# A change to a kernel

A Trainium2 kernel in Tile for eight cores. Each change is traced through the code before it is run; then its result is given, and at the end why.

## The reference

~~~python
import jax, jax.numpy as jnp
from jax import lax
import numpy as np
D_MODEL = 1024
BATCH = 1
SEQ = 2048
DEPTH = 1
D_MIX = D_MODEL
D_LRU = D_MIX // 2
LRU_HEADS = 8
LRU_HEAD_DIM = D_LRU // LRU_HEADS
LRU_CONV = 4
LRU_C = 8.0
D_POOL = D_MIX - D_LRU
POOL_WINDOWS = (2, 4, 8, 16)
POOL_GROUPS = len(POOL_WINDOWS)
POOL_GROUP_DIM = D_POOL // POOL_GROUPS
D_IN = 2 * D_LRU + D_POOL
D_FF = 3 * D_MODEL
FFN_CONV = 3
D_PLE = 256
EPS = 1e-6
kernel_name = 'hybrid_rglru_pool_block'
def rms_norm(x, g):
    xf = x.astype(jnp.float32)
    y = xf * lax.rsqrt(jnp.mean(xf * xf, axis=-1, keepdims=True) + EPS)
    return (y * g.astype(jnp.float32)).astype(x.dtype)
def causal_dwconv(x, w, b):
    k, c = w.shape
    y = lax.conv_general_dilated(x, w[:, None, :].astype(x.dtype), window_strides=(1,),
                                 padding=[(k - 1, 0)],
                                 dimension_numbers=('NWC', 'WIO', 'NWC'),
                                 feature_group_count=c)
    return y + b.astype(x.dtype)
def _lin_rec_combine(c1, c2):
    a1, b1 = c1
    a2, b2 = c2
    return a1 * a2, a2 * b1 + b2
def rg_lru(x, w_a, b_a, w_x, b_x, lam):
    bsz, s, _ = x.shape
    xf = x.astype(jnp.float32)
    xh = xf.reshape(bsz, s, LRU_HEADS, LRU_HEAD_DIM)
    r = jax.nn.sigmoid(jnp.einsum('bshi,hij->bshj', xh, w_a.astype(jnp.float32)).reshape(bsz, s, D_LRU) + b_a.astype(jnp.float32))
    i = jax.nn.sigmoid(jnp.einsum('bshi,hij->bshj', xh, w_x.astype(jnp.float32)).reshape(bsz, s, D_LRU) + b_x.astype(jnp.float32))
    log_a = -LRU_C * r * jax.nn.softplus(-lam.astype(jnp.float32))
    a = jnp.exp(log_a)
    mult = jnp.sqrt(-jnp.expm1(2.0 * log_a))
    _, h = lax.associative_scan(_lin_rec_combine, (a, mult * (i * xf)), axis=1)
    return h.astype(x.dtype)
def multiscale_pool(x, w_pool, b_pool, pool_scale):
    bsz, s, _ = x.shape
    xg = x.astype(jnp.float32).reshape(bsz, s, POOL_GROUPS, POOL_GROUP_DIM)
    cs = jnp.cumsum(xg, axis=1)
    count = jnp.arange(1, s + 1, dtype=jnp.float32)[None, :, None]
    outs = []
    for g, w in enumerate(POOL_WINDOWS):
        c = cs[:, :, g]
        lag = jnp.pad(c, ((0, 0), (w, 0), (0, 0)))[:, :s]
        mean = (c - lag) / jnp.minimum(count, float(w))
        outs.append(mean - xg[:, :, g])
    pooled = jnp.stack(outs, axis=2)
    y = jnp.einsum('bsgc,gcd->bsgd', pooled, w_pool.astype(jnp.float32)).reshape(bsz, s, D_POOL)
    y = (y + b_pool.astype(jnp.float32)) * pool_scale.astype(jnp.float32)
    return y.astype(x.dtype)
def setup_float32(seed: int = 0) -> dict:
    key = jax.random.key(0)
    ks = jax.random.split(key, 26)
    f32 = jnp.float32
    def nrm(k, shape, fan_in):
        return jax.random.normal(k, shape, f32) * (fan_in ** -0.5)
    def gain(k, shape):
        return 1.0 + 0.05 * jax.random.normal(k, shape, f32)
    def small(k, shape):
        return 0.02 * jax.random.normal(k, shape, f32)
    a_target = jax.random.uniform(ks[9], (DEPTH, D_LRU), f32, 0.9, 0.999)
    base = a_target ** (1.0 / LRU_C)
    lam = jnp.log(base) - jnp.log1p(-base)
    return {
        'x': jax.random.normal(ks[0], (BATCH, SEQ, D_MODEL), f32),
        'p': jax.random.normal(ks[1], (DEPTH, BATCH, SEQ, D_PLE), f32),
        'g_mix': gain(ks[2], (DEPTH, D_MODEL)),
        'w_in': nrm(ks[3], (DEPTH, D_MODEL, D_IN), D_MODEL),
        'w_conv_lru': nrm(ks[4], (DEPTH, LRU_CONV, D_LRU), LRU_CONV),
        'b_conv_lru': small(ks[5], (DEPTH, D_LRU)),
        'w_a': nrm(ks[6], (DEPTH, LRU_HEADS, LRU_HEAD_DIM, LRU_HEAD_DIM), LRU_HEAD_DIM),
        'b_a': small(ks[7], (DEPTH, D_LRU)),
        'w_x': nrm(ks[8], (DEPTH, LRU_HEADS, LRU_HEAD_DIM, LRU_HEAD_DIM), LRU_HEAD_DIM),
        'b_x': small(ks[10], (DEPTH, D_LRU)),
        'lam': lam,
        'w_pool': nrm(ks[11], (DEPTH, POOL_GROUPS, POOL_GROUP_DIM, POOL_GROUP_DIM), POOL_GROUP_DIM),
        'b_pool': small(ks[12], (DEPTH, D_POOL)),
        'pool_scale': gain(ks[13], (DEPTH, D_POOL)),
        'w_out': nrm(ks[14], (DEPTH, D_MIX, D_MODEL), D_MIX),
        'g_ffn': gain(ks[15], (DEPTH, D_MODEL)),
        'w_up': nrm(ks[16], (DEPTH, D_MODEL, 2 * D_FF), D_MODEL),
        'w_conv_ffn': nrm(ks[17], (DEPTH, FFN_CONV, 2 * D_FF), FFN_CONV),
        'b_conv_ffn': small(ks[18], (DEPTH, 2 * D_FF)),
        'w_down': nrm(ks[19], (DEPTH, D_FF, D_MODEL), D_FF),
        'g_ple': gain(ks[20], (DEPTH, D_MODEL)),
        'w_ple_gate': nrm(ks[21], (DEPTH, D_MODEL, D_MODEL), D_MODEL),
        'b_ple_gate': small(ks[22], (DEPTH, D_MODEL)),
        'w_ple_proj': nrm(ks[23], (DEPTH, D_PLE, D_MODEL), D_PLE),
        'g_final': gain(ks[24], (D_MODEL,)),
    }
def reference_float32(x, p, g_mix, w_in, w_conv_lru, b_conv_lru, w_a, b_a, w_x, b_x, lam,
              w_pool, b_pool, pool_scale, w_out, g_ffn, w_up, w_conv_ffn, b_conv_ffn,
              w_down, g_ple, w_ple_gate, b_ple_gate, w_ple_proj, g_final):
    h = x
    for i in range(DEPTH):
        u = rms_norm(h, g_mix[i])
        z = u @ w_in[i]
        z_lru = z[..., :D_LRU]
        z_gate = z[..., D_LRU:2 * D_LRU]
        z_pool = z[..., 2 * D_LRU:]
        xc = causal_dwconv(z_lru, w_conv_lru[i], b_conv_lru[i])
        y_lru = rg_lru(xc, w_a[i], b_a[i], w_x[i], b_x[i], lam[i]) * jax.nn.gelu(z_gate)
        y_pool = multiscale_pool(z_pool, w_pool[i], b_pool[i], pool_scale[i])
        h = h + jnp.concatenate([y_lru, y_pool], axis=-1) @ w_out[i]
        v = rms_norm(h, g_ffn[i])
        up = causal_dwconv(v @ w_up[i], w_conv_ffn[i], b_conv_ffn[i])
        gate = up[..., :D_FF]
        val = up[..., D_FF:]
        h = h + (jax.nn.gelu(gate) * val) @ w_down[i]
        q = rms_norm(h, g_ple[i])
        h = h + jax.nn.sigmoid(q @ w_ple_gate[i] + b_ple_gate[i]) * (p[i] @ w_ple_proj[i])
    return rms_norm(h, g_final)
_drawn_inputs = setup_float32
def setup_float32(seed=0):
    import zlib
    import numpy as np
    out = dict(_drawn_inputs(seed))
    spreads = {}
    factors = {'b_a': 36.713,
     'b_x': 28.019,
     'b_pool': 4.837,
     'b_conv_ffn': 4.577,
     'g_ple': 8.0,
     'b_ple_gate': 47.963}
    for name, (base, spread) in spreads.items():
        noise = np.random.default_rng([zlib.crc32(name.encode()), seed]).standard_normal(out[name].shape)
        drawn = base * np.exp(spread * noise) if base else spread * noise
        out[name] = __import__('jax').numpy.asarray(drawn.astype(out[name].dtype))
    for name, factor in factors.items():
        out[name] = (out[name] * factor).astype(out[name].dtype)
    return out
def setup_inputs():
    return {k: jnp.asarray(v).astype(jnp.bfloat16) for k, v in setup_float32(0).items()}
def reference(**inputs):
    out = reference_float32(**{k: v.astype(jnp.float32) for k, v in inputs.items()})
    return jax.tree.map(lambda v: v.astype(jnp.bfloat16), out)
~~~

## The kernel

This version passes the check below. Lines that stand in the diff are not repeated here, as marked.

~~~python
from contextlib import ExitStack
import numpy as np
from concourse import bass, mybir
from concourse.libnrt import (PhysicalAddress, get_dma_mask_from_physical,
                              logical_to_physical_core_id)
from concourse.masks import make_identity
AF = mybir.ActivationFunctionType
ALU = mybir.AluOpType
F32 = mybir.dt.float32
BF16 = mybir.dt.bfloat16
ET = mybir.EngineType
ALL = ("core_a", "core_b", "hbm")
P = 128
D = 1024
T = 256
HF = 2
J = T + HF
HX = 18
NX = T + HX
W = 512
KD = D // P
FF = 3072
NP = FF // P
EPS = 1e-6
GROUPS = [list(range(8))]
WINDOWS = (2, 4, 8, 16)
def input_shard_spec():
    return {"p": (None, None, ALL, None)}
def _core_tables():
    t = np.zeros((8, 64 + 64 + 80), np.float32)
    for c in range(8):
        t[c, 0] = 1.0 if c > 0 else 0.0
        m = np.array([1.0 if r < c else 0.0 for r in range(8)], np.float32)
        t[c, 8:40] = np.tile(m, 4)
        t[c, 40:72] = np.tile(1.0 - m, 4)
        for g, w in enumerate(WINDOWS):
            for j in range(HX):
                tok = c * T - HF + j
                t[c, 80 + g * HX + j] = w / min(max(tok, 0) + 1, w)
    return t
def kernel(tc, ins, outs):
    nc = tc.nc
    out = outs[0]
    x = ins["x"]
    act = nc.scalar.activation
    dve = nc.vector
    pool = nc.gpsimd
    mm = nc.tensor.matmul
    pid = nc.sync.partition_id()
    tab_np = _core_tables()
    NT = tab_np.shape[1]
    tab_d = nc.inline_tensor(tab_np, name="core_tab")
    with ExitStack() as es:
# ... lines 54 to 63 stand in the diff
            for h in range(parts):
                nc.sync.dma_start(
                    out=t[:, :, h * n:(h + 1) * n],
# ... lines 67 to 129 stand in the diff
        junk = mx.tile([P, D], BF16, name="junk")
        junk2 = mx.tile([P, D], BF16, name="junk2", tag="j2")
# ... lines 132 to 145 stand in the diff
            for h in range(2):
                k = 2 * kk + h
                sl = slice(k * P, (k + 1) * P)
                mm(pt_[:, h, HX:HX + P], xo[:, 0, sl], dgr[:, 0, :], start=True, stop=True,
# ... lines 150 to 205 stand in the diff
        zl = mx.tile([P, 4, NL], BF16, name="zl")
        xcb = mx.tile([P, 4, J], BF16, name="xcb")
        tg = mx.tile([P, 4, 2, J], F32, name="tg")
        vv = mx.tile([P, 4, J], F32, name="vv")
        vs = mx.tile([P, 4], F32, name="vs")
        av = mx.tile([P, 4, J], F32, name="av")
        a2 = mx.tile([P, 4, J], F32, name="a2")
        tt = mx.tile([P, 4, J], F32, name="tt", tag="tt")
        hh = mx.tile([P, 4, J], F32, name="hh")
        pp = mx.tile([P, 4, J], F32, name="pp")
        zp = mx.tile([P, 4, NZ], BF16, name="zp")
# ... lines 217 to 228 stand in the diff
                c = 2 * pr + h
                for k in range(4):
# ... lines 231 to 279 stand in the diff
            cc.remote_dma_broadcast_einops(
# ... lines 281 to 345 stand in the diff
        ch = mx.tile([P, 4, 8], F32, name="ch")
        co = mx.tile([P, 4, 8], F32, name="co")
        ev = every[:].rearrange("p r (c t) -> p t c r", t=2)
        flat = lambda t: t.rearrange("p c r -> p (c r)")
        mk = tab[:, 8:40].rearrange("p (c r) -> p c r", r=8)
        dve.tensor_tensor(ca[:], ev[:, 0], mk, ALU.mult)
        dve.tensor_tensor(ch[:], ev[:, 1], mk, ALU.mult)
        dve.tensor_tensor(flat(ca[:]), flat(ca[:]), tab[:, 40:72], ALU.add)
        dve.memset(ca[:, :, 0:1], 0.0)
        dve.tensor_tensor_scan(flat(co[:]), flat(ca[:]), flat(ch[:]), 0.0, ALU.mult, ALU.add)
# ... lines 356 to 361 stand in the diff
        sq = mx.tile([P, KD, J], BF16, name="sq", tag="dgc")
        hps = []
# ... lines 364 to 405 stand in the diff
        def fbias(i):
            return cf1[:, 48 + i:49 + i]
        mxs.close()
        fp = es.enter_context(tc.sbuf_pool(name="fp", bufs=1, reuse_waits="tile"))
        hF = fp.tile([P, NP, T], BF16, name="hF")
        w_up, w_down = ins["w_up"][0], ins["w_down"][0]
        bg_bc = cst.tile([P, D], BF16, name="bg_bc")
# ... lines 413 to 427 stand in the diff
                wg = wchunk(w_up, i // 4, "wg")
                wv_ = wchunk(w_up, 6 + i // 4, "wv")
                t = wd.tile([P, 4, D], BF16, name="wdn", tag="wdn")
# ... lines 431 to 441 stand in the diff
                t = fp.tile([P, T], F32, name="t", tag=f"t{half}", bufs=3)
                act(t[:], u[:, 2:2 + T], AF.Identity, scale=tap(2, ti), bias=fbias(ti))
                for k in (1, 0):
                    dve.scalar_tensor_tensor(t[:], u[:, k:k + T], tap(k, ti), t[:], ALU.mult, ALU.add)
                tl.append(t)
            act(tl[0][:], tl[0][:], AF.Gelu_apprx_tanh)
            dve.tensor_tensor(hF[:, i, :], tl[0][:], tl[1][:], ALU.mult)
# ... lines 449 to 454 stand in the diff
        nc.sync.dma_start(out=gf_bc[:], in_=ins["g_final"][None, :].partition_broadcast(P))
        for k in range(KD):
            for c in range(2):
                pool.tensor_scalar(wple[c][:, k, :], wple[c][:, k, :], cb_("g_ple", k), 1.0, ALU.mult, ALU.mult)
        for s_ in range(4):
            og.append(wp.tile([P, KD, W], BF16, name=f"og{s_}", tag="w"))
        st2 = fp.tile([P, 2, 16], F32, name="st2")
        ple = {}
        def norm_col(a, src, dst):
            lo, n = src
            t = st2[:, a, 14:15]
# ... lines 466 to 495 stand in the diff
            gp = ple[a, "gp"]
            nsub = D // width
            for j in range(nsub):
                lo = j * width
# ... lines 500 to 507 stand in the diff
                mm(h2, ident[:], lt[:, :width], start=False, stop=True, skip_group_check=True)
                act(jk[:, :width], h2, AF.Square, scale=1.0 / 32, accum_out=st2[:, a, 5 + j:6 + j])
# ... lines 510 to 519 stand in the diff
            s_ = 2 * a + n
            dst = og[s_]
            for arm in tc.SwitchCoreId([ET.Pool], n=128):
                r = arm.logical % 8
                phys = [logical_to_physical_core_id(arm.logical - r + q_, arm.node_id_4, trn_type="TRN2")
                        for q_ in range(8)]
                pa = PhysicalAddress.from_phys(phys[0], node_id=arm.node_id_4)
                cc.remote_dma(dst[:, r, :], fo[:], remote_sem=cc.sems[s_],
                              dma_engine_mask=get_dma_mask_from_physical(phys[r], phys[0]),
                              pid=pa.pnc, routing_id=pa.rid)
                if r == 0:
                    total = sum(get_dma_mask_from_physical(f, phys[0]).bit_count() for f in phys)
                    cc.wait_inc(cc.sems[s_], total, acquire=[dst[:]])
            view = out[0].rearrange("(r a p) f -> a p r f", r=8, a=2)[a][:, :, n * W:(n + 1) * W]
            with tc.If(pid == 0):
                nc.sync.dma_start(out=view, in_=dst[:])
        with tc.collective(replica_groups=GROUPS, shared_outs=[t[:] for t in og], sems=4) as cc:
            for i in range(NP - LAG, NP):
                for n in range(2):
                    down(0, i, n * W, W)
            for n in range(2):
                ple_part(0, n, n * W, W)
            norm_col(0, (0, 2), 4)
            for i in range(8):
                down(1, i, 0, W)
            ple_tr(0, 0, D)
            for i in range(8, NP):
                down(1, i, 0, W)
            ple_mm(0, range(KD))
            ple_part(1, 0, 0, W)
            for i in range(NP):
                down(1, i, W, 256)
            ple_out(0, W, cc)
            ple_tr(1, 0, W)
            ple_part(1, 1, W, 256)
            for i in range(12):
                down(1, i, W + 256, 256)
            ple_tr(1, W, 256)
            for i in range(12, NP):
                down(1, i, W + 256, 256)
            ple_part(1, 2, W + 256, 256)
            ple_mm(1, range(6))
            ple_tr(1, W + 256, 256)
            ple_mm(1, range(6, KD))
            norm_col(1, (0, 3), 4)
            ple_out(1, 256, cc)
~~~

## The check

Each version is built for the chip and then run in the instruction-level simulator with its race detector on. The run must end, and the outputs must be finite and agree with the reference within bounds. A version can fail by a data race, a semaphore race, a deadlock, NaN or inf, wrong values, a read of memory that it has not written, or a refusal by the build. The simulator fills memory that was never written with NaN and refuses most reads of bytes that still belong to an earlier tile. Tile gives a tile its slot at its first write; tiles of one tag take their slots in the order in which the code first writes them, while other ready work may be reordered; a deadlock over slots is found when the kernel is built.

## Change 1, to the kernel above

~~~diff
--- before.py
+++ after.py
@@ -54,10 +54,12 @@
         cst = es.enter_context(tc.sbuf_pool(name="cst", bufs=1))
         wp = es.enter_context(tc.sbuf_pool(name="wp", bufs=7))
         wd = es.enter_context(tc.sbuf_pool(name="wd", bufs=6))
-        ps = es.enter_context(tc.psum_pool(name="ps", bufs=4))
         es.enter_context(tc.manual_schedule(engines={ET.PE}))
+        front = ExitStack()
+        psa = front.enter_context(tc.psum_pool(name="psa", bufs=4))
+        front.enter_context(tc.manual_schedule(engines={ET.Activation, ET.DVE, ET.Pool}))
         def bank2(name, dt=F32):
-            return ps.tile([P, 2, W if dt == F32 else 2 * W], dt, name=name, tag="bk")
+            return psa.tile([P, 2, W if dt == F32 else 2 * W], dt, name=name, tag="bk2")
         def wchunk(src2d, c, name, parts=1):
             t = wp.tile([P, KD, W], BF16, name=name, tag="w")
             n = W // parts
@@ -67,63 +69,72 @@
                     in_=src2d[:, c * W + h * n:c * W + (h + 1) * n].rearrange("(k p) f -> p k f", p=P))
             return t
         xo = cst.tile([P, 2, D], BF16, name="xo")
-        xh = cst.tile([HX, D], BF16, name="xh")
+        xh = cst.tile([P, D], BF16, name="xh")
         tab = cst.tile([P, NT], F32, name="tab")
+        wab = cst.tile([P, 2, 4, P], BF16, name="wab")
+        stA = cst.tile([P, P], BF16, name="stA")
+        stB = cst.tile([P, P], BF16, name="stB")
+        warm = cst.tile([P, W], BF16, name="warm")
+        dve.memset(warm[:], 0.0)
+        dve.memset(stA[:], 0.0)
+        dve.memset(xh[:], 0.0)
+        dve.memset(wab[:], 0.0)
+        ident = cst.tile([P, P], BF16, name="ident")
+        make_identity(nc, ident[:])
         for a in range(2):
             nc.sync.dma_start(out=xo[:, a, :], in_=x[0, bass.ds(pid * T + a * P, P), :])
         hoff = (pid + 7) % 8 * T + (T - HX)
-        nc.sync.dma_start(out=xh[:], in_=x[0, bass.ds(hoff, HX), :])
+        nc.sync.dma_start(out=xh[:HX], in_=x[0, bass.ds(hoff, HX), :])
         w_in = ins["w_in"][0]
         w_lru = wchunk(w_in, 0, "w_lru", 2)
         nc.sync.dma_start(
             out=tab[:], in_=tab_d[bass.ds(pid, 1), :].partition_broadcast(P))
-        def rows_of(eng, names, nm):
-            aps = [(k, ins[k][0].rearrange("k c -> (k c)") if len(ins[k].shape) == 3 else ins[k][0])
-                   for k in names]
-            n = sum(ap.shape[0] for _, ap in aps) // P
-            t = cst.tile([n, P], BF16, name=nm)
+        def rows_of(eng, names, t):
             r, at = 0, {}
-            for k, ap in aps:
+            for k in names:
+                ap = ins[k][0]
+                ap = ap.rearrange("k c -> (k c)") if len(ap.shape) == 2 else ap
                 m = ap.shape[0] // P
                 eng.dma_start(out=t[r:r + m, :], in_=ap.rearrange("(r c) -> r c", c=P))
                 at[k] = r
                 r += m
-            return t, at, n
-        stA, atA, nA = rows_of(nc.scalar, ("g_mix", "w_conv_lru", "b_conv_lru", "b_a", "b_x", "lam"), "stA")
-        ident = cst.tile([P, P], BF16, name="ident")
-        make_identity(nc, ident[:])
-        wab = cst.tile([P, 2, 4, P], BF16, name="wab")
-        dve.memset(wab[:], 0.0)
+            return at, r
+        atA, nA = rows_of(nc.scalar, ("g_mix", "w_conv_lru", "b_conv_lru", "b_a", "b_x", "lam"), stA)
         for q, nm in enumerate(("w_a", "w_x")):
             wv = ins[nm][0].rearrange("(c two) i j -> two i c j", two=2)
             for h in range(2):
                 pool.dma_start(out=wab[h * 64:(h + 1) * 64, q, :, h * 64:(h + 1) * 64], in_=wv[h])
-        warm = cst.tile([P, W], BF16, name="warm")
-        dve.memset(warm[:], 0.0)
-        mean1 = cst.tile([P, P], BF16, name="mean1")
-        dve.memset(mean1[:], 1.0 / D)
-        mhalf = cst.tile([P, 1], F32, name="mhalf")
+        mhalf = cst.tile([P, 2], F32, name="mhalf")
         dve.memset(mhalf[:], -0.5)
         eps = cst.tile([P, 1], F32, name="eps")
         dve.memset(eps[:], EPS)
         dum = cst.tile([P, 1], F32, name="dum")
+        mean1 = cst.tile([P, P], BF16, name="mean1")
+        dve.memset(mean1[:], 1.0 / D)
         hid = cst.tile([P, P], BF16, name="hid")
         dve.tensor_scalar(hid[:], ident[:], 0.5, None, ALU.mult)
         wps = bank2("wps")
-        for i in range(10):
+        for i in range(17):
             mm(wps[:, 0, :], warm[:, :P], warm[:], start=True, stop=True)
         w_pl = wchunk(w_in, 2, "w_pl")
+        atB, nB = rows_of(nc.sync, ("b_pool", "pool_scale", "g_ffn", "g_ple"), stB)
+        wpool = cst.tile([P, 4, P], BF16, name="wpool")
+        nc.sync.dma_start(out=wpool[:], in_=ins["w_pool"][0].rearrange("g c d -> c g d"))
         w_gt = wchunk(w_in, 1, "w_gt")
-        w_out = [wchunk(ins["w_out"][0], c, f"w_out{c}") for c in range(2)]
+        w_out = [wchunk(ins["w_out"][0], c, f"w_out{c}") for c in (0, 1)]
+        stf = cst.tile([96, 2, P], BF16, name="stf")
+        wcf = ins["w_conv_ffn"][0].rearrange("k (r c) -> (k r) c", c=P)
+        nc.sync.dma_start(out=stf[0:96, 0, :], in_=wcf[0:96])
+        nc.sync.dma_start(out=stf[0:48, 1, :], in_=wcf[96:144])
+        nc.sync.dma_start(out=stf[48:96, 1, :], in_=ins["b_conv_ffn"][0].rearrange("(r c) -> r c", c=P))
+        ptok = cst.tile([P, 2, 256], BF16, name="ptok")
+        wproj = cst.tile([P, 2, D], BF16, name="wproj")
         def transpose_cols(src, n, name):
             pst = bank2("pst", BF16)
             nc.tensor.transpose(pst[:, 0, :n], src, ident[:n, :n])
             t = cst.tile([P, n], F32, name=name)
             dve.tensor_copy(t[:], pst[:, 0, :n])
             return t
-        colA = transpose_cols(stA[:], nA, "colA")
-        def ca_(nm, i=0, n=1):
-            return colA[:, atA[nm] + i:atA[nm] + i + n]
         mxs = ExitStack()
         mx = mxs.enter_context(tc.sbuf_pool(name="mx", bufs=1))
         stat = cst.tile([P, 8], F32, name="stat")
@@ -132,14 +143,20 @@
         act(junk[:], xo[:, 0, :], AF.Square, scale=1.0 / 32, accum_out=stat[:, 0:1])
         dve.scalar_tensor_tensor(junk2[:], xo[:, 1, :], 1.0 / D, xo[:, 1, :], ALU.mult, ALU.mult,
                                  accum_out=stat[:, 1:2])
-        act(junk[:HX], xh[:], AF.Square, scale=1.0 / 32, accum_out=stat[:HX, 2:3])
+        act(junk[:, :W], xh[:, :W], AF.Square, scale=1.0 / 32, accum_out=stat[:, 2:3])
+        dve.scalar_tensor_tensor(junk2[:, W:], xh[:, W:], 1.0 / D, xh[:, W:], ALU.mult, ALU.mult,
+                                 accum_out=stat[:, 3:4])
         dgr = mx.tile([P, 3, P], BF16, name="dgr")
-        for a in range(3):
-            n = HX if a == 2 else P
-            pool.tensor_scalar(stat[:n, 3 + a:4 + a], stat[:n, a:a + 1], EPS, 1.0, ALU.add, ALU.mult)
-            pool.tensor_tensor(stat[:n, 3 + a:4 + a], stat[:n, 3 + a:4 + a], mhalf[:n], ALU.pow)
-            dve.tensor_scalar(dgr[:n, a, :n], ident[:n, :n], stat[:n, 3 + a:4 + a],
-                              tab[:n, 0:1] if a == 2 else 1.0, ALU.mult, ALU.mult)
+        pool.tensor_scalar(stat[:, 4:6], stat[:, 0:2], EPS, 1.0, ALU.add, ALU.mult)
+        pool.tensor_tensor(stat[:, 4:6], stat[:, 4:6], mhalf[:], ALU.pow)
+        pool.tensor_scalar(stat[:, 6:7], stat[:, 2:3], stat[:, 3:4], EPS, ALU.add, ALU.add)
+        pool.tensor_tensor(stat[:, 6:7], stat[:, 6:7], mhalf[:, 0:1], ALU.pow)
+        colA = transpose_cols(stA[:], P, "colA")
+        def ca_(nm, i=0, n=1):
+            return colA[:, atA[nm] + i:atA[nm] + i + n]
+        for a in range(2):
+            dve.tensor_scalar(dgr[:, a, :], ident[:], stat[:, 4 + a:5 + a], None, ALU.mult)
+        dve.tensor_scalar(dgr[:, 2, :HX], ident[:, :HX], stat[:, 6:7], tab[:, 0:1], ALU.mult, ALU.mult)
         uT = mx.tile([P, KD, NX], BF16, name="uT", tag="uT")
         for kk in range(KD // 2):
             pt_ = bank2("ptr")
@@ -150,56 +167,44 @@
                    skip_group_check=True)
                 mm(pt_[:, h, HX + P:NX], xo[:, 1, sl], dgr[:, 1, :], start=False, stop=True,
                    skip_group_check=True)
-                mm(pt_[:, h, 0:HX], xh[:, sl], dgr[:HX, 2, :HX], start=False, stop=True,
+                mm(pt_[:, h, 0:HX], xh[:, sl], dgr[:, 2, :HX], start=False, stop=True,
                    skip_group_check=True)
-                if h:
-                    dve.tensor_scalar(uT[:, k, :], pt_[:, h, :NX], ca_("g_mix", k), None, ALU.mult)
-                else:
-                    act(uT[:, k, :], pt_[:, h, :NX], AF.Identity, scale=ca_("g_mix", k))
+            act(uT[:, 2 * kk, :], pt_[:, 0, :NX], AF.Identity, scale=ca_("g_mix", 2 * kk))
+            dve.tensor_scalar(uT[:, 2 * kk + 1, :], pt_[:, 1, :NX], ca_("g_mix", 2 * kk + 1), None, ALU.mult)
+        dgc = mx.tile([P, 4, 4, P], BF16, name="dgc", tag="dgc")
+        diag = [(lambda c=c, k=k: dve.tensor_scalar(
+            dgc[:, k, c, :], ident[:], ca_("w_conv_lru", 4 * k + c), 0.5, ALU.mult, ALU.mult))
+            for c in range(4) for k in range(4)]
         sm = cst.tile([P, 24, 4], F32, name="sm")
         lam = ca_("lam", 0, 4)
         neg, ab, e, d2, s, s2, q, sp, s4 = (sm[:, i, :] for i in range(9))
-        dve.tensor_scalar(neg, lam, -1.0, None, ALU.mult)
-        dve.tensor_tensor(ab, lam, neg, ALU.max)
-        act(e, ab, AF.Exp, scale=-1.0)
-        dve.tensor_scalar(d2, e, 2.0, None, ALU.add)
-        dve.reciprocal(d2, d2)
-        dve.tensor_tensor(s, e, d2, ALU.mult)
-        dve.tensor_tensor(s2, s, s, ALU.mult)
-        dve.tensor_scalar(q, s2, 1.0 / 13, None, ALU.mult)
-        for c in (11, 9, 7, 5, 3):
-            dve.scalar_tensor_tensor(q, q, 1.0 / c, s2, ALU.add, ALU.mult)
-        dve.scalar_tensor_tensor(q, q, 1.0, s, ALU.add, ALU.mult)
-        dve.tensor_scalar(sp, neg, 0.0, None, ALU.max)
-        dve.scalar_tensor_tensor(sp, q, 2.0, sp, ALU.mult, ALU.add)
-        dve.tensor_scalar(s4, sp, 4.0, None, ALU.mult)
-        dgc = mx.tile([P, 4, 4, P], BF16, name="dgc", tag="dgc")
-        for c in range(4):
-            for k in range(4):
-                pool.tensor_scalar(dgc[:, k, c, :], ident[:], ca_("w_conv_lru", 4 * k + c), 0.5,
-                                   ALU.mult, ALU.mult)
-        stB, atB, nB = rows_of(pool, ("g_ffn", "b_pool", "pool_scale", "g_ple"), "stB")
-        wpool = cst.tile([P, 4, P], BF16, name="wpool")
-        pool.dma_start(out=wpool[:], in_=ins["w_pool"][0].rearrange("g c d -> c g d"))
-        ptok = cst.tile([P, 2, 256], BF16, name="ptok")
-        pool.dma_start(out=ptok[:], in_=ins["p"][0, 0].rearrange("(a q) c -> q a c", q=P))
-        wproj = cst.tile([P, 2, D], BF16, name="wproj")
-        pool.dma_start(out=wproj[:], in_=ins["w_ple_proj"][0].rearrange("(k q) f -> q k f", q=P))
-        stf = cst.tile([96, 2, P], BF16, name="stf")
-        wcf = ins["w_conv_ffn"][0].rearrange("k (r c) -> (k r) c", c=P)
-        pool.dma_start(out=stf[0:96, 0, :], in_=wcf[0:96])
-        pool.dma_start(out=stf[0:48, 1, :], in_=wcf[96:144])
-        pool.dma_start(out=stf[48:96, 1, :], in_=ins["b_conv_ffn"][0].rearrange("(r c) -> r c", c=P))
+        soft = [lambda: dve.tensor_scalar(neg, lam, -1.0, None, ALU.mult),
+                lambda: dve.tensor_tensor(ab, lam, neg, ALU.max),
+                lambda: (act(e, ab, AF.Exp, scale=-1.0),
+                         dve.tensor_scalar(sp, neg, 0.0, None, ALU.max)),
+                lambda: None,
+                lambda: None,
+                lambda: dve.tensor_scalar(d2, e, 2.0, None, ALU.add),
+                lambda: dve.reciprocal(d2, d2),
+                lambda: dve.tensor_tensor(s, e, d2, ALU.mult),
+                lambda: dve.tensor_tensor(s2, s, s, ALU.mult),
+                lambda: dve.tensor_scalar(q, s2, 1.0 / 13, None, ALU.mult)]
+        for c_ in (11, 9, 7, 5, 3):
+            soft.append(lambda c_=c_: dve.scalar_tensor_tensor(q, q, 1.0 / c_, s2, ALU.add, ALU.mult))
+        soft += [lambda: dve.scalar_tensor_tensor(q, q, 1.0, s, ALU.add, ALU.mult),
+                 lambda: dve.scalar_tensor_tensor(sp, q, 2.0, sp, ALU.mult, ALU.add),
+                 lambda: dve.tensor_scalar(s4, sp, 4.0, None, ALU.mult)]
+        for i in range(max(len(diag), len(soft))):
+            if i < len(diag):
+                diag[i]()
+            if i < len(soft):
+                soft[i]()
         def bias_rows(dst, row):
-            mm(dst, stA[:], hid[:nA, row:row + 1].to_broadcast([nA, J]), start=False, stop=True)
-        def inproj2(w, pr, lo, name):
-            z = bank2(name)
-            for h in range(2):
-                c = 2 * pr + h
-                for k in range(KD):
-                    mm(z[:, h, :NX - lo], w[:, k, c * P:(c + 1) * P], uT[:, k, lo:],
-                       start=(k == 0), stop=(k == KD - 1))
-            return z
+            mm(dst, stA[:], hid[:, row:row + 1].to_broadcast([P, J]), start=False, stop=True)
+        def inproj(z, w, c, lo):
+            for k in range(KD):
+                mm(z[:, c % 2, :NX - lo], w[:, k, c * P:(c + 1) * P], uT[:, k, lo:],
+                   start=(k == 0), stop=(k == KD - 1))
         LZ = HX - HF - 3
         NL = NX - LZ
         NZ = NX - 1
@@ -217,12 +222,9 @@
         yT = mx.tile([P, KD, J], BF16, name="yT")
         mine = mx.tile([P, 4, 2], F32, name="mine")
         every = mx.tile([P, 8, 8], F32, name="every")
-        def lru_in(pr):
-            z = inproj2(w_lru, pr, LZ, "zl")
-            if pr:
-                dve.tensor_copy(zl[:, 2:4, :], z[:, :, :NL])
-            else:
-                act(zl[:, 0:2, :], z[:, :, :NL], AF.Identity)
+        zero = mx.tile([P, J], F32, name="zero")
+        wpa = cst.tile([P, 3, 4, P], BF16, name="wpa")
+        pool.memset(zero[:], 0.0)
         def lru_conv(pr):
             xc = bank2("xc")
             for h in range(2):
@@ -231,49 +233,84 @@
                     mm(xc[:, h, :J], dgc[:, k, c, :], zl[:, c, k:k + J], start=(k == 0), stop=False)
                 bias_rows(xc[:, h, :J], atA["b_conv_lru"] + c)
             act(xcb[:, 2 * pr:2 * pr + 2, :], xc[:, :, :J], AF.Identity)
-        def lru_gate(c):
+        def gate_mm(c):
             g = bank2("g")
-            for q, nm in enumerate(("b_a", "b_x")):
-                mm(g[:, q, :J], wab[:, q, c, :], xcb[:, c, :], start=True, stop=False)
-                bias_rows(g[:, q, :J], atA[nm] + c)
+            for q_, nm in enumerate(("b_a", "b_x")):
+                mm(g[:, q_, :J], wab[:, q_, c, :], xcb[:, c, :], start=True, stop=False)
+                bias_rows(g[:, q_, :J], atA[nm] + c)
+            return g
+        def gate_act(c, g):
             act(tg[:, c, :, :], g[:, :, :J], AF.Tanh)
             dve.scalar_tensor_tensor(vv[:, c, :], tg[:, c, 0, :], 1.0, s4[:, c:c + 1].to_broadcast([P, J]),
                                      ALU.add, ALU.mult, accum_out=vs[:, c:c + 1])
-        def lru_decay(pr):
+        def pr_(t, pr):
+            return t[:, 2 * pr:2 * pr + 2, :]
+        def gx(pr):
+            return tg[:, 2 * pr:2 * pr + 2, 1, :]
+        def pool_in(pr):
+            z = bank2("zp")
+            inproj(z, w_pl, 2 * pr, 1)
+            inproj(z, w_pl, 2 * pr + 1, 1)
+            return z
+        l1 = mx.tile([P, 4, NZ], BF16, name="l1", tag="l1")
+        l2 = mx.tile([P, 3, NZ], BF16, name="l2", tag="l2")
+        def pool_sums(pr):
             sl = slice(2 * pr, 2 * pr + 2)
-            act(tt[:, sl, :], vv[:, sl, :], AF.Tanh)
-            act(a2[:, sl, :], vv[:, sl, :], AF.Exp, scale=-2.0)
-            act(av[:, sl, :], vv[:, sl, :], AF.Exp, scale=-1.0)
-            gx = tg[:, sl, 1, :]
-            dve.scalar_tensor_tensor(gx, gx, 1.0, xcb[:, sl, :], ALU.add, ALU.mult)
-            dve.scalar_tensor_tensor(a2[:, sl, :], a2[:, sl, :], 1.0, tt[:, sl, :], ALU.add, ALU.mult)
-        def lru_scan(pr):
-            sl = slice(2 * pr, 2 * pr + 2)
-            gx = tg[:, sl, 1, :]
-            act(a2[:, sl, :], a2[:, sl, :], AF.Sqrt)
-            dve.tensor_tensor(gx, a2[:, sl, :], gx, ALU.mult)
-            dve.tensor_scalar(tg[:, sl, 1, 0:HF], tg[:, sl, 1, 0:HF], tab[:, 0:1], None, ALU.mult)
+            pool.tensor_tensor(l1[:, sl, 1:], zp[:, sl, 1:], zp[:, sl, :NZ - 1], ALU.add)
+            lo = max(2 * pr, 1)
+            pool.tensor_tensor(l2[:, lo - 1:2 * pr + 1, 3:], l1[:, lo:2 * pr + 2, 3:],
+                               l1[:, lo:2 * pr + 2, 1:NZ - 2], ALU.add)
+        z0 = bank2("zl")
+        inproj(z0, w_lru, 0, LZ)
+        inproj(z0, w_lru, 1, LZ)
+        act(pr_(zl, 0), z0[:, :, :NL], AF.Identity)
+        z1 = bank2("zl")
+        inproj(z1, w_lru, 2, LZ)
+        lru_conv(0)
+        inproj(z1, w_lru, 3, LZ)
+        dve.tensor_copy(pr_(zl, 1), z1[:, :, :NL])
+        g0 = gate_mm(0)
+        g1 = gate_mm(1)
+        gate_act(0, g0)
+        gate_act(1, g1)
+        lru_conv(1)
+        act(pr_(tt, 0), pr_(vv, 0), AF.Tanh)
+        zq0 = pool_in(0)
+        act(pr_(a2, 0), pr_(vv, 0), AF.Exp, scale=-2.0)
+        dve.scalar_tensor_tensor(gx(0), gx(0), 1.0, pr_(xcb, 0), ALU.add, ALU.mult)
+        g2 = gate_mm(2)
+        g3 = gate_mm(3)
+        gate_act(2, g2)
+        gate_act(3, g3)
+        dve.scalar_tensor_tensor(pr_(a2, 0), pr_(a2, 0), 1.0, pr_(tt, 0), ALU.add, ALU.mult)
+        dve.tensor_copy(pr_(zp, 0), zq0[:, :, :NZ])
+        act(pr_(tt, 1), pr_(vv, 1), AF.Tanh)
+        act(pr_(a2, 1), pr_(vv, 1), AF.Exp, scale=-2.0)
+        dve.scalar_tensor_tensor(gx(1), gx(1), 1.0, pr_(xcb, 1), ALU.add, ALU.mult)
+        dve.scalar_tensor_tensor(pr_(a2, 1), pr_(a2, 1), 1.0, pr_(tt, 1), ALU.add, ALU.mult)
+        dve.tensor_tensor(vs[:], vs[:], vv[:, :, T], ALU.subtract)
+        dve.tensor_tensor(vs[:], vs[:], vv[:, :, T + 1], ALU.subtract)
+        for g, w in enumerate(WINDOWS):
+            pool.tensor_scalar(wpa[:, 0, g, :], wpool[:, g, :], 1.0 / w, 1.0, ALU.mult, ALU.mult)
+            pool.tensor_scalar(wpa[:, 1, g, :], wpool[:, g, :], -1.0, 1.0, ALU.mult, ALU.mult)
+        pool_sums(0)
+        act(pr_(av, 0), pr_(vv, 0), AF.Exp, scale=-1.0)
+        act(pr_(av, 1), pr_(vv, 1), AF.Exp, scale=-1.0)
+        act(mine[:, :, 0], vs[:], AF.Exp, scale=-1.0)
+        zq1 = pool_in(1)
+        act(pr_(a2, 0), pr_(a2, 0), AF.Sqrt)
+        act(pr_(a2, 1), pr_(a2, 1), AF.Sqrt)
+        dve.tensor_copy(pr_(zp, 1), zq1[:, :, :NZ])
+        def p_scan(c):
+            dve.tensor_tensor_scan(pp[:, c, :], av[:, c, :], zero[:], 1.0, ALU.mult, ALU.add)
+        for pr in range(2):
+            if pr == 0:
+                p_scan(0)
+            dve.tensor_tensor(gx(pr), pr_(a2, pr), gx(pr), ALU.mult)
+            dve.tensor_scalar(gx(pr)[:, :, 0:HF], gx(pr)[:, :, 0:HF], tab[:, 0:1], None, ALU.mult)
             for c in (2 * pr, 2 * pr + 1):
                 dve.tensor_tensor_scan(hh[:, c, :], av[:, c, :], tg[:, c, 1, :], 0.0, ALU.mult, ALU.add)
-        def pool_in(pr):
-            z = inproj2(w_pl, pr, 1, "zp")
-            act(zp[:, 2 * pr:2 * pr + 2, :], z[:, :, :NZ], AF.Identity)
-        lru_in(0)
-        lru_in(1)
-        lru_conv(0)
-        pool_in(0)
-        lru_conv(1)
-        lru_gate(0)
-        lru_gate(1)
-        lru_gate(2)
-        lru_gate(3)
-        lru_decay(0)
-        lru_decay(1)
-        dve.tensor_tensor(vs[:], vs[:], vv[:, :, T], ALU.subtract)
-        dve.tensor_tensor(vs[:], vs[:], vv[:, :, T + 1], ALU.subtract)
-        act(mine[:, :, 0], vs[:], AF.Exp, scale=-1.0)
-        lru_scan(0)
-        lru_scan(1)
+        pool_sums(1)
         dve.tensor_copy(mine[:, :, 1], hh[:, :, T - 1])
         with tc.collective(replica_groups=GROUPS, shared_outs=[every[:]], sems=1) as cc:
             (recv,) = cc.sems
@@ -281,65 +318,52 @@
                 every[:], mine[:].rearrange("p a b -> p (a b)"), remote_sem=recv,
                 repeat="R p f -> S p R f")
             cc.wait_inc(recv, 16, acquire=[every[:]])
-        pool_in(1)
-        wpa = cst.tile([P, 2, 4, P], BF16, name="wpa")
-        for g, w in enumerate(WINDOWS):
-            pool.tensor_scalar(wpa[:, 0, g, :], wpool[:, g, :], 1.0 / w, 1.0, ALU.mult, ALU.mult)
-            pool.tensor_scalar(wpa[:, 1, g, :], wpool[:, g, :], -1.0, 1.0, ALU.mult, ALU.mult)
-        colB = transpose_cols(stB[:], nB, "colB")
+        zg = []
+        for pr in range(2):
+            z = bank2("zg")
+            inproj(z, w_gt, 2 * pr, HX - HF)
+            inproj(z, w_gt, 2 * pr + 1, HX - HF)
+            zg.append(z)
+        colB = transpose_cols(stB[:nB], nB, "colB")
+        cf0 = transpose_cols(stf[:, 0, :], 96, "cf0")
+        cf1 = transpose_cols(stf[:, 1, :], 96, "cf1")
         def cb_(nm, i=0, n=1):
             return colB[:, atB[nm] + i:atB[nm] + i + n]
         bps = sm[:, 12, :]
         dve.tensor_tensor(bps, cb_("b_pool", 0, 4), cb_("pool_scale", 0, 4), ALU.mult)
+        p_scan(1)
+        gg = mx.tile([P, 4, J], F32, name="gg", tag="tt")
+        for pr in range(2):
+            act(pr_(gg, pr), zg[pr][:, :, :J], AF.Gelu_apprx_tanh)
         NS = NZ - J + HX
-        lv = mx.tile([P, 4, 4, NS], F32, name="lv", tag="j2")
+        o = NZ - J
+        l3 = mx.tile([P, 2, NS], F32, name="l3")
+        l4 = mx.tile([P, NS], F32, name="l4")
         sbc = mx.tile([P, 4, HX], BF16, name="sbc")
-        cur = zp
-        for g, w in enumerate(WINDOWS):
-            h = w // 2
-            src = zp[:, g:, :] if g == 0 else lv[:, g - 1, g:, :]
-            pool.tensor_tensor(lv[:, g, g:, w - 1:NS], src[:, :, w - 1:NS], src[:, :, w - 1 - h:NS - h], ALU.add)
-            pool.tensor_tensor(sbc[:, g, :], lv[:, g, g, NS - HX:NS],
-                               tab[:, 80 + g * HX:80 + (g + 1) * HX], ALU.mult)
-        o = NZ - J
+        pool.tensor_tensor(l3[:, :, 7:], l2[:, 1:3, 7:NS], l2[:, 1:3, 3:NS - 4], ALU.add)
+        pool.tensor_tensor(l4[:, 15:], l3[:, 1, 15:], l3[:, 1, 7:NS - 8], ALU.add)
+        for g, src in enumerate((l1[:, 0], l2[:, 0], l3[:, 0], l4)):
+            pool.tensor_tensor(sbc[:, g, :], src[:, o:NS], tab[:, 80 + g * HX:80 + (g + 1) * HX], ALU.mult)
         for pr in range(2):
             yp = bank2("yp")
             for h in range(2):
                 g = 2 * pr + h
-                w = WINDOWS[g]
+                src = l1[:, 0] if g == 0 else l2[:, g - 1]
                 mm(yp[:, h, :J], wpa[:, 1, g, :], zp[:, g, o:], start=True, stop=False,
                    skip_group_check=True)
-                for sft in range(w):
-                    mm(yp[:, h, HX:J], wpa[:, 0, g, :], zp[:, g, o + HX - sft:NZ - sft], start=False,
-                       stop=(sft == w - 1), skip_group_check=True)
+                for sft in range(0, WINDOWS[g], 4):
+                    mm(yp[:, h, HX:J], wpa[:, 0, g, :], src[:, o + HX - sft:NZ - sft], start=False,
+                       stop=False, skip_group_check=True)
                 mm(yp[:, h, 0:HX], wpa[:, 0, g, :], sbc[:, g, :], start=False, stop=True,
                    skip_group_check=True)
+            for h in range(2):
+                g = 2 * pr + h
                 act(yT[:, 4 + g, :], yp[:, h, :J], AF.Identity, scale=cb_("pool_scale", g),
                     bias=bps[:, g:g + 1])
-        pT = mx.tile([P, 2, T], BF16, name="pT")
-        ptb = bank2("ptb", BF16)
-        for k in range(2):
-            for a in range(2):
-                nc.tensor.transpose(ptb[:, 0, k * T + a * P:k * T + (a + 1) * P],
-                                    ptok[:, a, k * P:(k + 1) * P], ident[:])
-        dve.tensor_copy(pT[:].rearrange("p k t -> p (k t)"), ptb[:, 0, :2 * T])
-        proj = cst.tile([P, 2, D], BF16, name="proj")
-        for a in range(2):
-            pj = bank2("pj")
-            for n in range(2):
-                for k in range(2):
-                    mm(pj[:, n, :], pT[:, k, a * P:(a + 1) * P], wproj[:, k, n * W:(n + 1) * W],
-                       start=(k == 0), stop=(k == 1))
-            act(proj[:, a, :].rearrange("p (n f) -> p n f", n=2), pj[:], AF.Identity, scale=0.5)
-        gg = mx.tile([P, 4, J], F32, name="gg", tag="tt")
-        for pr in range(2):
-            z = inproj2(w_gt, pr, HX - HF, "zg")
-            act(gg[:, 2 * pr:2 * pr + 2, :], z[:, :, :J], AF.Gelu_apprx_tanh)
         act(dum[:], gg[:, 3, J - 1:J], AF.Sqrt, scale=0.0)
-        zero = mx.tile([P, J], F32, name="zero")
-        pool.memset(zero[:], 0.0)
         for c in range(4):
-            dve.tensor_tensor_scan(pp[:, c, :], av[:, c, :], zero[:], 1.0, ALU.mult, ALU.add)
+            if c > 1:
+                p_scan(c)
             dve.tensor_tensor(pp[:, c, :], pp[:, c, :], gg[:, c, :], ALU.mult)
             pool.tensor_tensor(hh[:, c, :], hh[:, c, :], gg[:, c, :], ALU.mult)
         ca = mx.tile([P, 4, 8], F32, name="ca")
@@ -356,6 +380,12 @@
         for c in range(4):
             dve.scalar_tensor_tensor(yT[:, c, :], pp[:, c, :], co[:, c, 7:8], hh[:, c, :],
                                      ALU.mult, ALU.add)
+        front.close()
+        ps = es.enter_context(tc.psum_pool(name="ps", bufs=8, reuse_waits="tile"))
+        def bank(name, dt=F32):
+            return ps.tile([P, W if dt == F32 else 2 * W], dt, name=name, tag="bk")
+        mid = ExitStack()
+        mid.enter_context(tc.manual_schedule(engines={ET.Activation, ET.DVE, ET.Pool}))
         hT = cst.tile([P, KD, J], BF16, name="hT")
         vT = cst.tile([P, KD, J], BF16, name="vT")
         hg = mx.tile([P, KD, J], BF16, name="hg", tag="uT")
@@ -364,42 +394,43 @@
         def wo(d, k):
             return w_out[d // 4][:, k, (d % 4) * P:(d % 4 + 1) * P]
         for d in range(KD):
-            if d % 2 == 0:
-                hps.append(bank2("hp"))
-            hp = hps[d // 2][:, d % 2, :]
+            hp = bank("hp")
+            hps.append(hp)
             sl = slice(d * P, (d + 1) * P)
             for k in range(4):
                 mm(hp[:, :J], wo(d, 4 + k), yT[:, 4 + k, :], start=(k == 0), stop=False,
                    skip_group_check=True)
-            mm(hp[:, 0:HF], xh[:, sl], ident[:HX, HX - HF:HX], start=False, stop=False,
+            mm(hp[:, 0:HF], xh[:, sl], ident[:, HX - HF:HX], start=False, stop=False,
                skip_group_check=True)
             for a in range(2):
                 mm(hp[:, HF + a * P:HF + (a + 1) * P], xo[:, a, sl], ident[:], start=False, stop=False,
                    skip_group_check=True)
         for k in range(2):
             for d in range(KD):
-                mm(hps[d // 2][:, d % 2, :J], wo(d, k), yT[:, k, :], start=False, stop=False,
-                   skip_group_check=True)
+                mm(hps[d][:, :J], wo(d, k), yT[:, k, :], start=False, stop=False, skip_group_check=True)
         for d in range(KD):
-            hp = hps[d // 2][:, d % 2, :]
+            hp = hps[d]
             for k in range(2, 4):
                 mm(hp[:, :J], wo(d, k), yT[:, k, :], start=False, stop=(k == 3), skip_group_check=True)
             act(sq[:, d, :], hp[:, :J], AF.Square)
-            dve.tensor_copy(hT[:, d, :], hp[:, :J])
+            if d in (1, 3, 5):
+                act(hT[:, d, :], hp[:, :J], AF.Identity)
+            else:
+                dve.tensor_copy(hT[:, d, :], hp[:, :J])
+        for d in (0, 2, 1, 4, 3, 6, 5, 7):
             dve.tensor_scalar(hg[:, d, :], hT[:, d, :], cb_("g_ffn", d), None, ALU.mult)
-        ss = bank2("ss")
+        ss = bank("ss")
         for d in range(KD):
-            mm(ss[:, 0, :J], mean1[:], sq[:, d, :], start=(d == 0), stop=(d == KD - 1))
+            mm(ss[:, :J], mean1[:], sq[:, d, :], start=(d == 0), stop=(d == KD - 1))
+        rf = mx.tile([P, J], F32, name="rf")
         rs = mx.tile([P, J], BF16, name="rs")
-        rf = mx.tile([P, J], F32, name="rf")
-        act(rf[:], ss[:, 0, :J], AF.Sqrt, bias=eps[:])
+        act(rf[:], ss[:, :J], AF.Sqrt, bias=eps[:])
         with nc.allow_low_precision(reason="scale of bf16 activations"):
             dve.reciprocal(rs[:], rf[:])
         dve.tensor_scalar(rs[:, 0:HF], rs[:, 0:HF], tab[:, 0:1], None, ALU.mult)
         for d in range(KD):
             dve.tensor_tensor(vT[:, d, :], hg[:, d, :], rs[:], ALU.mult)
-        cf0 = transpose_cols(stf[:, 0, :], 96, "cf0")
-        cf1 = transpose_cols(stf[:, 1, :], 96, "cf1")
+        mid.close()
         def tap(k, i):
             r = k * 48 + i
             return (cf0 if r < 96 else cf1)[:, r % 96:r % 96 + 1]
@@ -413,15 +444,32 @@
         gf_bc = cst.tile([P, D], BF16, name="gf_bc")
         acc = {}
         for a in range(2):
-            acc[a] = bank2("acc")
+            acc[a] = [bank("acc"), bank("acc")]
             for d in range(KD):
-                mm(acc[a][:, d // 4, (d % 4) * P:(d % 4 + 1) * P],
+                mm(acc[a][d // 4][:, (d % 4) * P:(d % 4 + 1) * P],
                    hT[:, d, HF + a * P:HF + (a + 1) * P], ident[:],
                    start=(d % 4 == 0), stop=False, skip_group_check=True)
         def down(a, i, lo, n):
-            mm(acc[a][:, lo // W, lo % W:lo % W + n], hF[:, i, a * P:(a + 1) * P],
+            mm(acc[a][lo // W][:, lo % W:lo % W + n], hF[:, i, a * P:(a + 1) * P],
                wdn[i // 4][:, i % 4, lo:lo + n], start=False, stop=(i == NP - 1), skip_group_check=True)
         wdn, wple, og = [], [], []
+        pT = fp.tile([P, 2, T], BF16, name="pT")
+        proj = cst.tile([P, 2, D], BF16, name="proj")
+        def proj_part(j):
+            if j == 0:
+                ptb = bank("ptb", BF16)
+                for k in range(2):
+                    for a in range(2):
+                        nc.tensor.transpose(ptb[:, k * T + a * P:k * T + (a + 1) * P],
+                                            ptok[:, a, k * P:(k + 1) * P], ident[:])
+                dve.tensor_copy(pT[:].rearrange("p k t -> p (k t)"), ptb[:, :2 * T])
+                return
+            a, n = (j - 1) // 2, (j - 1) % 2
+            pj = bank("pj")
+            for k in range(2):
+                mm(pj[:], pT[:, k, a * P:(a + 1) * P], wproj[:, k, n * W:(n + 1) * W],
+                   start=(k == 0), stop=(k == 1))
+            act(proj[:, a, n * W:(n + 1) * W], pj[:], AF.Identity, scale=0.5)
         LAG = 2
         for i in range(NP):
             if i % 4 == 0:
@@ -431,11 +479,13 @@
                 nc.sync.dma_start(out=t[:], in_=w_down[i * P:(i + 4) * P, :].rearrange(
                     "(k p) f -> p k f", p=P))
                 wdn.append(t)
+                if i == 0:
+                    nc.sync.dma_start(out=ptok[:], in_=ins["p"][0, 0].rearrange("(a q) c -> q a c", q=P))
+                    nc.sync.dma_start(out=wproj[:], in_=ins["w_ple_proj"][0].rearrange("(k q) f -> q k f", q=P))
             cs = slice((i % 4) * P, (i % 4 + 1) * P)
             tl = []
-            u2 = bank2("u")
             for half, w in enumerate((wg, wv_)):
-                u = u2[:, half, :]
+                u = bank("u")
                 for k in range(KD):
                     mm(u[:, :J], w[:, k, cs], vT[:, k, :], start=(k == 0), stop=(k == KD - 1))
                 ti = half * NP + i
@@ -449,6 +499,8 @@
             if i >= LAG:
                 for n in range(2):
                     down(0, i - LAG, n * W, W)
+            if i >= 8 and i % 3 == 2 and (i - 8) // 3 < 5:
+                proj_part((i - 8) // 3)
         for c in range(2):
             wple.append(wchunk(ins["w_ple_gate"][0], c, f"wple{c}"))
         nc.sync.dma_start(out=bg_bc[:], in_=ins["b_ple_gate"][0:1, :].partition_broadcast(P))
@@ -466,30 +518,30 @@
             dve.tensor_scalar(t, st2[:, a, lo:lo + 1], st2[:, a, lo + 1:lo + 2], EPS, ALU.add, ALU.add)
             for j in range(2, n):
                 dve.tensor_tensor(t, t, st2[:, a, lo + j:lo + j + 1], ALU.add)
-            pool.tensor_tensor(st2[:, a, dst:dst + 1], t, mhalf[:], ALU.pow)
+            pool.tensor_tensor(st2[:, a, dst:dst + 1], t, mhalf[:, 0:1], ALU.pow)
         def ple_part(a, j, lo, n):
             if a not in ple:
                 hb = fp.tile([P, D], BF16, name="hb", tag="hb", bufs=2)
                 jk = fp.tile([P, W], BF16, name="jk", tag="jk", bufs=2)
                 qT = fp.tile([P, D], BF16, name="qT", tag="qT", bufs=2)
-                ple[a] = hb, jk, qT, bank2("qps", BF16)
+                ple[a] = hb, jk, qT, bank("qps", BF16)
             hb, jk, qT, qps = ple[a]
-            src = acc[a][:, lo // W, lo % W:lo % W + n]
+            src = acc[a][lo // W][:, lo % W:lo % W + n]
             dve.tensor_copy(hb[:, lo:lo + n], src)
             act(jk[:, :n], src, AF.Square, scale=1.0 / 32, accum_out=st2[:, a, j:j + 1])
         def ple_tr(a, lo, n):
             hb, jk, qT, qps = ple[a]
             for k in range(lo // P, (lo + n) // P):
-                nc.tensor.transpose(qps[:, 0, k * P:(k + 1) * P], hb[:, k * P:(k + 1) * P], ident[:])
-            dve.tensor_copy(qT[:, lo:lo + n], qps[:, 0, lo:lo + n])
+                nc.tensor.transpose(qps[:, k * P:(k + 1) * P], hb[:, k * P:(k + 1) * P], ident[:])
+            dve.tensor_copy(qT[:, lo:lo + n], qps[:, lo:lo + n])
         def ple_mm(a, ks):
             hb, jk, qT, qps = ple[a]
             if 0 in ks:
-                ple[a, "gp"] = bank2("gp")
+                ple[a, "gp"] = [bank("gp"), bank("gp")]
             gp = ple[a, "gp"]
             for n in range(2):
                 for k in ks:
-                    mm(gp[:, n, :], qT[:, k * P:(k + 1) * P], wple[n][:, k, :],
+                    mm(gp[n][:], qT[:, k * P:(k + 1) * P], wple[n][:, k, :],
                        start=(k == 0), stop=(k == KD - 1))
         def ple_out(a, width, cc):
             hb, jk, qT, qps = ple[a]
@@ -500,8 +552,8 @@
                 ns = slice(lo, lo + width)
                 lg = fp.tile([P, W], F32, name="lg", tag="lg", bufs=2)
                 lt = fp.tile([P, W], BF16, name="lt", tag="lt", bufs=2)
-                h2 = acc[a][:, lo // W, lo % W:lo % W + width]
-                dve.scalar_tensor_tensor(lg[:, :width], gp[:, lo // W, lo % W:lo % W + width],
+                h2 = acc[a][lo // W][:, lo % W:lo % W + width]
+                dve.scalar_tensor_tensor(lg[:, :width], gp[lo // W][:, lo % W:lo % W + width],
                                          st2[:, a, 4:5], bg_bc[:, ns], ALU.mult, ALU.add)
                 act(lt[:, :width], lg[:, :width], AF.Tanh, scale=0.5)
                 dve.scalar_tensor_tensor(lt[:, :width], lt[:, :width], 1.0, proj[:, a, ns], ALU.add, ALU.mult)
@@ -510,10 +562,10 @@
             norm_col(a, (5, nsub), 10)
             r = st2[:, a, 10:11]
             fo = [fp.tile([P, W], BF16, name="fo", tag="fo", bufs=4) for _ in range(2)]
-            dve.scalar_tensor_tensor(fo[0][:], acc[a][:, 0, :], r, gf_bc[:, :W], ALU.mult, ALU.mult)
+            dve.scalar_tensor_tensor(fo[0][:], acc[a][0][:], r, gf_bc[:, :W], ALU.mult, ALU.mult)
             gather(a, 0, fo[0], cc)
             fs = fp.tile([P, W], BF16, name="fs", tag="fs", bufs=1)
-            act(fs[:], acc[a][:, 1, :], AF.Identity, scale=r)
+            act(fs[:], acc[a][1][:], AF.Identity, scale=r)
             dve.tensor_tensor(fo[1][:], fs[:], gf_bc[:, W:], ALU.mult)
             gather(a, 1, fo[1], cc)
         def gather(a, n, fo, cc):
~~~

### Trace

1. Inventory, in diff order.
- Pools: `psa` (4 slots of two PSUM banks, tag "bk2"), and manual order for Activation, DVE and Pool inside `front`.
- Constants: `xh` and `stA` become full height and are zeroed by memset; `rows_of` fills given tiles; `mhalf` becomes [P,2]; `stf`, `wpool` and `stB` load through sync.
- Statistics: `stat` columns 0..6, `dgr`, 128-row halo matmuls, `colA` over 128 columns.
- `diag` and `soft` interleave on DVE; `inproj` takes a caller's tile.
- Gates, decay, scans and pooling are reordered; `l1`..`l4` replace `lv`; `zero` and `p_scan` move earlier.
- `ps` has 8 one-bank slots, tag "bk", after `front.close()`; `hps`, `ss`, `acc`, `u`, `qps` and `gp` become single banks.
- `proj_part` runs inside the FFN loop; `ptok` and `wproj` load at `i == 0`.

2. Halo rows. Do the 128-row operands contain unwritten bytes? `dve.memset(xh[:], 0.0)` precedes the DMA to `xh[:HX]`, so rows 18..127 are zero. Their statistic is 0+0+EPS, giving a finite pow. `dgr[:, 2, :HX]` is written on all rows, with `ident[:, :HX]` zero below row 17, and only those 18 columns are read. The two half sums use 1/32 squared and 1/D, both 1/1024. The later `ident[:, HX - HF:HX]` selects rows 16 and 17. `mhalf[:]` matches `stat[:, 4:6]` in width. The halo product is right.

3. Bias rows. `stA` holds 8+16+4+4+4+4 = 40 rows, the rest zero by memset. `hid[:, row:row + 1]` has 0.5 in one row, so 128-row contraction gives 0.5 times that row. `stB` is not memset, but `transpose_cols(stB[:nB], nB, ...)` reads rows 0..23 only, and 4+4+8+8 = 24 were written.

4. `soft` and `diag`. Late binding of `q`, `s`, `e`: nothing rebinds them before the loop calls the lambdas; `c_` and `c,k` are bound as defaults. `sp` is first max(neg,0), then 2q+sp, then `s4`. `ab` is written before the Exp and `e` before `d2`. There are 16 diag calls and 18 soft calls; both lists run out under their bounds.

5. Slots of "bk2". Can a PE first write wait on a reader behind it? The order is wps, pst, four ptr, z0, z1, xc, g0, g1, xc, zq0, g2, g3, zq1, zg0, zg1, colB, cf0, cf1, yp0, yp1. At `g3` at most zq0, g2, g3 and a finishing xc are live; xc's reader, `act(xcb...)`, comes earlier. At cf1, zg0 and zg1 are still live, since their Gelu comes later in the text. Two slots remain for the transposes. Even if cf1 had to take zg0's slot, Gelu on Activation needs only zg and the released `tt`; the `tt` readers are the earlier DVE products, and no DVE copy of cf1 stands before it on Activation. No cycle arises.

6. LRU data. `act(pr_(zl, 0)...)` and the DVE copy for pair 1 write each half before its `lru_conv`. The last tap reads columns 3..260 of NL = 261. `vs` gets all four accumulations before the subtractions. `av` of both pairs precedes `p_scan(0)`. `pool.memset(zero[:], 0.0)` comes much earlier. p_scan calls are 0, 1, then c = 2 and 3 in the final loop: four in all. `hh` is copied into `mine` before Pool multiplies it by `gg`; that write-after-read is between tracked tile accesses, for which Tile emits the semaphore.

7. Pool sums. NX = 274, NZ = 273, J = 258, o = 15, NS = 33. `pool_sums(0)`: l1 groups 0 and 1 columns 1..272, l2 slot 0 from group 1. `pool_sums(1)`: lo = 2, l2 slots 1 and 2 from groups 2 and 3; both inputs have 270 columns. Matmul trips: window 2 uses l1 at shift 0; window 4 uses l2 at 0; window 8 at 0, 4; window 16 at 0, 4, 8, 12. The lowest column read is 33-12 = 21, above l2's first written column 3. l3 writes 7..32 from 7..32 and 3..28; l4 writes 15..32 from l3 at 15..32 and 7..24. `sbc` reads 15..32 of each, all written. The sums equal the windows; bf16 rounding of l1 and l2 is about 2^-9 relative.

8. SBUF space. cst sums to 39,312 bytes: xo 4096, wproj 4096, proj 4096, hT and vT 4128 each, wpa 3072, the rest smaller. wp is 57,344 and wd 49,152, together 145,808. mx: junk pair 4096, dgr 768, uT 4384, tag dgc 4128, zl 2088, xcb 2064, tg 8256, six 4128 tiles 24,768, zp 2184, yT 4128, zero 1032, l1..l4 4218, rf and rs 1548, small ones 832; sum 64,494. The total is 210,302. Rounding to 32 bytes adds a few hundred. The Trainium skill's SBUF page gives about 208 KiB usable, 212,992. About 2 KiB remain, so it fits, though narrowly. `fp` replaces `mx` with less.

9. PSUM after the switch. psa and ps each take all 8 banks, but `front.close()` comes before ps and `reuse_waits="tile"` orders the reuse. The eight hp tiles fill it; `ss` takes hps[0]'s bank after the Square and copy of d = 0, which stand earlier on Activation and DVE. acc takes four banks, leaving four for u, ptb and pj. The tail holds at most acc 4, gp 2 and qps 1 = 7. The two gp1 banks come after `ple_out(0, W, cc)`, whose reads free gp0, and its matmuls precede on PE. No cycle.

10. Accumulation bits. The Trainium skill's PSUM page says a first matmul clears its whole bank's bits. Each acc bank gets `start` only at d = 0 or 4, before its other columns. `gp[n]` starts at k = 0 in its own bank, and the range(6, 8) pass has no start. yp has one start per bank, per h. Nothing clears a partial sum.

11. Bank sharing by engines. ptr halves read by Activation and DVE lie in different banks. Square and DVE copy of one hp bank are accesses to one tile, which Tile serializes by bank.

12. proj. The loop hits i = 8, 11, 14, 17, 20, so parts 0..4 all run: pT first, then four halves, written before ple_out reads `proj`. The ptok and wproj DMAs are at i = 0. `wproj` and `ptok` have no other writer.

13. Collective under manual Pool order. The broadcast stands before `wait_inc` on every core, and `mine` depends on nothing behind the wait. l3, l4 and sbc follow it without feeding it.

14. No fault was found. The riskiest new access is the cf1 transpose while both zg tiles are live, closed by the Gelu on Activation that waits on nothing behind cf1; the narrow SBUF sum comes second. The forecast is a pass.

Verdict before the run: it passes the check (chance of passing: 77 in 100).

### Result

The version passed the check.

## Why change 1 passed

A near version produced NaN or inf:

~~~text
concourse.bass_interp.WorkerFailure: Worker process crashed during simulation: 1 (exit code 1), 2 (exit code 1), 3 (exit code 1), 4 (exit code 1), 5 (exit code 1), 6 (exit code 1), 7 (exit code 1), 8 (exit code 1)
Worker 1 raised bass_rust.NonfiniteError: pst_505 has 13312 nan elements, 81.25%
(The other workers' errors are in this exception's `raised`, and on stderr.)
~~~

From that version to this one:

~~~diff
--- before.py
+++ after.py
@@ -325,5 +325,5 @@
             inproj(z, w_gt, 2 * pr + 1, HX - HF)
             zg.append(z)
-        colB = transpose_cols(stB[:], P, "colB")
+        colB = transpose_cols(stB[:nB], nB, "colB")
         cf0 = transpose_cols(stf[:, 0, :], 96, "cf0")
         cf1 = transpose_cols(stf[:, 1, :], 96, "cf1")
~~~

The weak place is `stB`. It became a full `[P, P]` tile, but unlike `stA` it gets no memset. `rows_of` fills 4 + 4 + 8 + 8 = 24 rows for `b_pool`, `pool_scale`, `g_ffn` and `g_ple`; rows 24 to 127 are never written. `colB = transpose_cols(stB[:nB], nB, "colB")` with nB = 24 transposes and copies only the written rows, and `cb_` reads only columns 0 to 23.

The near version used `transpose_cols(stB[:], P, "colB")`, as `colA` does for `stA`. `stA` has only 40 loaded rows too, but `dve.memset(stA[:], 0.0)` makes the other 88 zero. The message, "pst_505 has 13312 nan elements, 81.25%", matches exactly: 128 - 24 = 104 unwritten rows, 104 x 128 = 13312, out of 128 x 128 = 16384. Every column of the transposed block that came from an unwritten row was NaN.

The deciding rule comes from the check's statement and the message: memory never written holds NaN, and here the run fails with a transpose carrying it into PSUM and `dve.tensor_copy` reading it there, even though `cb_` reads none of those columns. The message does not say whether the transpose or the `dve.tensor_copy` that reads its output raised the error.

The kernel before the change had a tile of exactly n rows, so `stB[:]` was fully written there.

On a chip. No chip run of this version is shown, and a pass in the simulator leaves that open.

The trace in hindsight. The forecast was right. Step 3 decided it: "`stB` is not memset, but `transpose_cols(stB[:nB], nB, ...)` reads rows 0..23 only", with 4+4+8+8 = 24. The NaN share confirms that count. Step 14 ranked the cf1 slot and the SBUF sum as riskiest; the pass settles that the build found no slot cycle and that the space fits, in the builder's count. Recounted, the SBUF total is 210,302 bytes before padding, about 2,500 under the usable space of about 208 KiB. Step 9 leans on `reuse_waits="tile"`, whose working is not printed.

To carry over. When a change widens a staging tile to all 128 partitions, compare the rows the loads write with the rows each transpose or matmul reads, tile by tile: one that is zeroed first may be read whole, one that is not is safe when sliced to its written rows.
